# A change to a kernel

A Trainium2 kernel in raw Bass. Each change is traced through the code before it is run; then its result is given, and at the end why.

## The inputs

From the reference program:

~~~python
D_MODEL = 1024
BATCH = 1
SEQ = 512
DEPTH = 1
HEAD_DIM = 64
DIL_CONFIGS = ((128, 1), (512, 4), (2048, 16))
N_DIL_GROUPS = 3
DIL_HEADS = 4
DIL_WIDTH = DIL_HEADS * HEAD_DIM
MOBA_HEADS = 8
MOBA_WIDTH = MOBA_HEADS * HEAD_DIM
MOBA_BLOCK = 256
MOBA_TOPK = 3
MOBA_QCHUNK = 16
RMS_EPS = 1e-6
NEG_INF = -1e30
SPLIT_SIZES = (N_DIL_GROUPS * 3 * DIL_WIDTH, DIL_WIDTH, 3 * MOBA_WIDTH, MOBA_WIDTH, D_MODEL, D_MODEL)
IN_COLS = N_DIL_GROUPS * 3 * DIL_WIDTH + DIL_WIDTH + 4 * MOBA_WIDTH + 2 * D_MODEL
kernel_name = 'hybrid_dilated_moba_gated'
_drawn_inputs = setup_inputs
def setup_inputs(seed: int = 0) -> dict:
    key = jax.random.key(seed)
    ks = jax.random.split(key, 8)
    x = jax.random.normal(ks[0], (BATCH, SEQ, D_MODEL), jnp.float32)
    norm_g = 1.0 + 0.05 * jax.random.normal(ks[1], (DEPTH, D_MODEL), jnp.float32)
    w_in = jax.random.normal(ks[2], (DEPTH, D_MODEL, IN_COLS), jnp.float32) * D_MODEL ** -0.5
    b_merge = 0.1 * jax.random.normal(ks[3], (DEPTH, 2 * D_MODEL), jnp.float32)
    w_pa = jax.random.normal(ks[4], (DEPTH, DIL_WIDTH, D_MODEL), jnp.float32) * DIL_WIDTH ** -0.5
    w_pb = jax.random.normal(ks[5], (DEPTH, MOBA_WIDTH, D_MODEL), jnp.float32) * MOBA_WIDTH ** -0.5
    w_out = jax.random.normal(ks[6], (DEPTH, D_MODEL, D_MODEL), jnp.float32) * D_MODEL ** -0.5
    final_g = 1.0 + 0.05 * jax.random.normal(ks[7], (D_MODEL,), jnp.float32)
    return {'x': x, 'norm_g': norm_g, 'w_in': w_in, 'b_merge': b_merge,
            'w_pa': w_pa, 'w_pb': w_pb, 'w_out': w_out, 'final_g': final_g}
def setup_inputs(seed=0):
    import zlib
    import numpy as np
    out = dict(_drawn_inputs(seed))
    spreads = {}
    factors = {'norm_g': 3.942, 'b_merge': 8.0}
    for name, (base, spread) in spreads.items():
        noise = np.random.default_rng([zlib.crc32(name.encode()), seed]).standard_normal(out[name].shape)
        drawn = base * np.exp(spread * noise) if base else spread * noise
        out[name] = jnp.asarray(drawn.astype(out[name].dtype))
    for name, factor in factors.items():
        out[name] = (out[name] * factor).astype(out[name].dtype)
    return out
~~~

## The kernel

This version passes the check below. Parts that the changes do not touch are left out, as marked.

~~~python
from contextlib import ExitStack
import concourse.bass as bass
from concourse import mybir
import numpy as np
F32 = mybir.dt.float32
F32R = mybir.dt.float32r
I32 = mybir.dt.int32
ALU = mybir.AluOpType
ACT = mybir.ActivationFunctionType
AX = mybir.AxisListType
P = 128
SEQ = 512
D = 1024
TT = SEQ // P
KT_D = D // P
HD = 64
HU = 4
UW = HU * HD
EPS = 1e-6
BIG = 1e32
BAND, QUAD, HEX, FULL = range(4)
UNITS = [BAND, QUAD, HEX, FULL, FULL]
RESIDUE = (QUAD, HEX)
NU = len(UNITS)
NH = NU * HU
NDIL = 3
DIL = [1, 4, 16]
C_A = NDIL * 3 * UW
C_ZA = C_A
C_B = C_ZA + UW
C_ZB = C_B + 3 * 2 * UW
C_RA = C_ZB + 2 * UW
C_RB = C_RA + D
def slopes(n):
    return [float(np.float32(2.0 ** (-8.0 * (i + 1) / n))) for i in range(n)]
SLOPE = slopes(NDIL * HU) + slopes(2 * HU)
CHUNKS = []
# ... lines 38 to 44 left out
ND = D // P
for j in range(ND // 2):
    CHUNKS += [("ra", C_RA + 256 * j), ("rb", C_RB + 256 * j), ("y", 256 * j)]
NS = 2 * len(CHUNKS)
OUT_AT = len(CHUNKS) - 3
LOADS = [("w", c) for c in range(OUT_AT)] + [("out", 0), ("out", 1)] + \
        [("w", c) for c in range(OUT_AT, len(CHUNKS))] + [("out", 2), ("out", 3)]
NRAW = 3
FIRST_K = 4
HALVED = 2
WARM = 14
NRING = 4
SKEW = 8
APART = 64
RING = 2 * (2 * KT_D * P + APART)
LOAD_OF = {item: n for n, item in enumerate(LOADS)}
def step_kind(n):
    return CHUNKS[n // 2][0]
def unit_step(u, kind, j):
    return 2 * [c[0] for c in CHUNKS[:3 * (u + 1)]].index(kind, 3 * u) + j
def stacks_before(n):
    return 2 * sum(1 for m in range(n) if stacks(m))
def k_stacks_before(n):
    return 2 * sum(1 for m in range(n) if stacks(m) and step_kind(m) == "k")
def q_stacks_before(n):
    return 2 * sum(1 for m in range(n) if stacks(m) and step_kind(m) == "q")
def pbank(n):
    return n % 2
def stacks(n):
    return n < 6 * NU and step_kind(n) in "kq"
def last_user(n):
    return max([m for m in range(n) if m % 2 == n % 2 and step_kind(m) != "y"], default=None)
def in_residues(n):
    return n < 6 * NU and step_kind(n) == "v" and UNITS[n // 6] in (QUAD, HEX)
def residue_values_before(n):
    return sum(1 for m in range(n) if in_residues(m))
def taken_count(n):
    return sum(1 for m in range(n + 1)
               if m % 2 == n % 2 and step_kind(m) != "y" and not stacks(m) and not in_residues(m))
def ysteps(n):
    return sum(1 for m in range(n) if step_kind(m) == "y")
def fills(kind):
    if kind == FULL:
        return [(0, P * (i + 1), [(i, 0, 0, P * (i + 1))]) for i in range(TT)]
    if kind == BAND:
        return [(P, 512, [(0, P, 0, P), (1, 256, 0, 256)]),
                (0, 512, [(2, 0, P, 256), (3, 256, 2 * P, 256)])]
    return [(0, 256, [(i, 256 * (i % 2), P * i, P) for i in (2 * f, 2 * f + 1)]) for f in range(2)]
def prow(kind):
    if kind == FULL:
        return [(P * i * (i + 1) // 2, P * (i + 1)) for i in range(TT)]
    if kind == BAND:
        return [(P, P), (256, 256), (512, 256), (768, 256)]
    return [(P * i, P) for i in range(TT)]
def pfill(kind, f):
    if kind == FULL:
        return P * f * (f + 1) // 2
    return 256 * f if kind in RESIDUE else 512 * f
def blocks(kind):
    out = []
    for i, (at, n) in enumerate(prow(kind)):
        for b in range(n // P):
            kt = b if kind == FULL else (i - n // P + 1 + b if kind == BAND else i)
            out.append((i, kt, at + P * b))
    return sorted(out, key=lambda b: b[1]) if kind == FULL else out
T_KEYS = []
for _kt in range(TT):
    T_KEYS.append((sum(n for _, n in T_KEYS), max(SEQ - P * _kt, 256)))
T_ZERO = T_KEYS[-1][0]
T_FILL = 4 * P
T_WIDE = 3 * T_FILL
def minima(kind):
    if kind == FULL:
        return [(i, 1, i) for i in range(TT)]
    if kind == BAND:
        return [(0, 1, 0), (1, 1, 0), (2, 2, 1)]
    return [(0, TT, 1)]
GROUPS = [(i, 512 * e, 512) for i in range(TT) for e in range(2)]
GROUPS[-1:] = [(TT - 1, 512, 256), (TT - 1, 768, 256)]
def groups_of(i):
    return [g for g, (tile, _, _) in enumerate(GROUPS) if tile == i]
class Head:
    pass
HEADS = []
# ... lines 129 to 138 left out
TURN_BANK = []
# ... lines 140 to 143 left out
def bank_turns(b, fill):
    return TURN_BANK[:fill].count(b)
def scores_slot(h):
    return 6 * (h // HU + 1) + h % HU
SCORES = {scores_slot(h): h for h in range(NH)}
TURNS = {scores_slot(h) + 1: h for h in range(NH)}
VALUES = {scores_slot(h) + 2: h for h in range(NH)}
MISC = []
COEF = scores_slot(NDIL * HU - 1) + 2
COEF_END = COEF + 5
SCALED = [COEF + 6, COEF + 6, COEF + 7]
NTURN = 2
MISC += [(COEF + 7 + 2 * g + c, (c, g)) for g in range(NTURN) for c in range(2)]
LAST_MISC = scores_slot(NH - 1) + 2
GATED = [(LAST_MISC, "a", 0), (LAST_MISC, "b", 0), (LAST_MISC, "b", 1),
         (LAST_MISC + 1, "a", 1), (LAST_MISC + 1, "b", 2), (LAST_MISC + 1, "b", 3)]
def gated_in(slot):
    return [n for n, g in enumerate(GATED) if g[0] == slot]
def hybrid_layer_program(nc, x, norm_g, w_in, b_merge, w_pa, w_pb, w_out, final_g, out):
    stats_dram = nc.dram_tensor("stats_by_position", (SEQ, NDIL * 8), F32, kind="Internal").ap()
    top = ExitStack()
    with top:
        def sb(name, shape, dt, stack=top):
            return stack.enter_context(nc.sbuf_tensor(name, shape, dt))
        def sem(name):
            return top.enter_context(nc.semaphore(name))
# ... lines 170 to 181 left out
        d_hex = sb("d_hex", [P, P], F32)
        ident = sb("ident", [P, P], F32)
        vecs = sb("vecs", [24, P], F32)
        gb = sb("gb", [P, 24], F32)
        hbias = sb("hbias", [P, 16], F32)
        ss = sb("ss", [P, TT], F32)
        ss_part = sb("ss_part", [P, 2], F32)
        out_ss = sb("out_ss", [P, len(GROUPS)], F32)
        unread = sb("unread", [P, 1], F32)
        var = sb("var", [P, TT], F32)
        rvar = sb("rvar", [P, TT], F32)
        mean = sb("mean", [P, len(GROUPS)], F32)
        rms = sb("rms", [P, TT], F32)
        rstd = sb("rstd", [P, 2 * TT], F32)
        dstack = ExitStack()
        d_full = sb("d_full", [P, 512], F32, dstack)
        d_band = sb("d_band", [P, 512], F32, dstack)
        dstack.close()
        fg = sb("fg", [P, D], F32)
        hstack = ExitStack()
        hT_hi = sb("hT_hi", [P, KT_D, SEQ], F32R, hstack)
        hT_lo = sb("hT_lo", [P, KT_D, SEQ], F32R, hstack)
        xstack = ExitStack()
        xs = sb("xs", [P, TT, D], F32, xstack)
        squares = sb("squares", [P, TT, D], F32, xstack)
        xstack.close()
        astack = ExitStack()
        probs = sb("probs", [P, 2, 1280], F32, astack)
        KTs = sb("KTs", [P, HU, 2, SEQ], F32R, astack)
        QTs = sb("QTs", [P, HU, SEQ], F32R, astack)
        with ExitStack() as stack:
            V_even = sb("V_even", [P, TT, UW], F32, stack)
# ... lines 214 to 249 left out
        ps = top.enter_context(nc.psum_tensor("ps", [P, 8, 512], F32))
        def ybank(n):
            return SB if ysteps(n) % 2 == 0 else TB
        SB, TB, PVB, MB = 2, 4, 6, 7
        TURN_BANKS = [TB, TB + 1, MB]
        OUT_BANKS = [6, 7, 0, 1, 2, 3, 4, 5, 6]
        x_in = [sem(f"x_in{i}") for i in range(TT)]
        vec_in = sem("vec_in")
        fg_in = sem("fg_in")
        raw_in = [sem(f"raw_in{i}") for i in range(NRAW)]
        first_half_in = [sem(f"first_half_in{i}") for i in range(2)]
        const_step = sem("const_step")
        consts_ready = sem("consts_ready")
        squared = sem("squared")
        act_chain = sem("act_chain")
        dve_chain = sem("dve_chain")
        var_ready = sem("var_ready")
        rstd_ready = sem("rstd_ready")
        x_scaled = sem("x_scaled")
        x_scaled_low = sem("x_scaled_low")
        first_hi = sem("first_hi")
        first_lo = sem("first_lo")
        vecs_turned = sem("vecs_turned")
        gb_ready = sem("gb_ready")
        x_turned = sem("x_turned")
        hT_hi_ready = sem("hT_hi_ready")
# ... lines 276 to 327 left out
        w_in_t = w_in.rearrange("(k p) c -> p k c", p=P)
        w_pa_t = w_pa.rearrange("(k p) c -> p k c", p=P)
        w_pb_t = w_pb.rearrange("(k p) c -> p k c", p=P)
        w_out_t = w_out.rearrange("(k p) c -> p k c", p=P)
        x_t = x.rearrange("b (n p) d -> p (b n) d", p=P)
        out_t = out.rearrange("b (n p) d -> p (b n) d", p=P)
        def raw_waits(item, half=0):
            if item == ("w", 0):
                return first_half_in[half], 16
            n = LOAD_OF[item]
            count = 0
            for m in range(n % NRAW, n + 1, NRAW):
                k, c = LOADS[m]
                count += 0 if m == 0 else 32 if k == "w" and CHUNKS[c][0] == "y" else 16
            return raw_in[n % NRAW], count
        def halves_before(n):
            return (2 * sum(1 for k, _ in LOADS[:n + 1] if k == "w"),
                    2 * sum(1 for k, _ in LOADS[:n + 1] if k == "out"))
        def raw_half(n):
            slot = LOAD_OF[("w", n // 2)] % NRAW
            kt = 6 if step_kind(n) == "y" else KT_D
            return raw[:, slot, 0:kt * 256].rearrange("p (k c) -> p k c", k=kt)[:, :, P * (n % 2):P * (n % 2) + P], kt
        def ring_at(n):
            return KT_D * P * (n % NRING) + APART * (n % NRING // 2) + (SKEW if step_kind(n) == "v" else 0)
        def ring(t, n, kt):
            at = ring_at(n)
            return t[:, at:at + kt * P].rearrange("p (k c) -> p k c", k=kt)
        def raw_out(k):
            return raw[:, LOAD_OF[("out", k // 2)] % NRAW, D * (k % 2):D * (k % 2) + D]
        def wo(part, k):
            a, b = (wo_a_hi, wo_b_hi) if part == "hi" else (wo_a_lo, wo_b_lo)
            return a[:, k, :] if k < 5 else b[:, k - 5, :]
        def pair_ring(t, n):
            at = ring_at(n // 2 * 2)
            return t[:, at:at + 2 * KT_D * P].rearrange("p (j c) -> p j c", j=2)
        def residue_order(kind, t):
            return t if kind in (BAND, FULL) else t.rearrange("p (i r) -> p r i", r=TT)
        def residue_major(kind, t):
            return t if kind in (BAND, FULL) else t.rearrange("p (r i) -> p r i", r=TT)
        def nmin(h, i, n=1):
            if h.unit < NDIL:
                return stats[:, i:i + n, 8 * h.unit + h.local]
            return fmin[:, h.n - NDIL * HU, i:i + n]
        def row_sum(h, i):
            if h.unit < NDIL:
                return stats[:, i, 8 * h.unit + HU + h.local:8 * h.unit + HU + h.local + 1]
            return fsum[:, h.n - NDIL * HU, i:i + 1]
        def split_values(u):
            return V_split_odd if u % 2 else V_split_even
        def v_steps_before(n):
            return sum(1 for m in range(n) if step_kind(m) == "v" and UNITS[m // 6] == FULL)
        def turned_columns(t, f):
            t = t[:, T_FILL * f:T_FILL * f + T_FILL]
            return t if f < 2 else t.rearrange("p (a b c) -> p a b c", a=2, b=2)[:, :, 0, :]
        def halves(e):
            return slice(HD * e, HD * e + HD), slice(HD - HD * e, 2 * HD - HD * e)
        def before_in_place(n):
            last = HEADS[HU * (n // 6 - 1) + 2 * (n % 2) + 1]
            return last.s0 + len(last.fills)
        def turn_taken_wait(eng, fill):
            b = TURN_BANK[fill]
            eng.wait_ge(turn_taken[b], bank_turns(b, fill + 1))
        def proj_taken_wait(eng, n):
            if stacks(n) and step_kind(n) == "k":
                eng.wait_ge(k_low, k_stacks_before(n) + 2)
            elif stacks(n):
                eng.wait_ge(stacked, q_stacks_before(n) + 2)
            elif in_residues(n):
                eng.wait_ge(v_rows_ready, residue_values_before(n) + 1)
            else:
                eng.wait_ge(proj_taken[pbank(n)], taken_count(n))
        block = top.enter_context(nc.Block())
        @block.sync
        def _(sp):
            for i in range(TT):
                sp.dma_start(xs[:, i, :], x_t[:, i, :]).then_inc(x_in[i], 16)
            def place_values(u):
                V = V_odd if u % 2 else V_even
                sp.wait_ge(v_rows_ready, 2 * u)
                sp.wait_ge(valued, HU * (u - 1))
                for t in range(TT):
                    sp.dma_start(V[32 * t:32 * t + 32, :, :],
                                 V_rows[:, t, :]).then_inc(v_placed, 16)
            def copy_keys(n):
                j = n % 2
                for e in range(2):
                    same, other = halves(e)
                    sp.wait_ge(k_low, k_stacks_before(n) + e + 1)
                    heads = KTs[:, 2 * j + e, :, :].bitcast(F32)
                    sp.dma_start(heads[other, :, :], heads[same, :, :]).then_inc(k_copied[j], 16)
            for n, (k, c) in enumerate(LOADS):
                for m in range(6 * NU):
# ... lines 420 to 424 left out
                if n == NRAW:
                    sp.wait_ge(first_lo, 1)
                if n >= NRAW:
                    ring_n, out_n = halves_before(n - NRAW)
                    sp.wait_ge(hi_ready, ring_n)
                    sp.wait_ge(lo_ready, ring_n)
                    if out_n:
                        sp.wait_ge(wo_hi_ready, out_n)
                        sp.wait_ge(wo_lo_ready, out_n)
                slot, s = raw[:, n % NRAW, :], raw_in[n % NRAW]
                if k == "out":
                    sp.dma_start(slot.rearrange("p (k c) -> p k c", k=2), w_out_t[:, 2 * c:2 * c + 2, :]).then_inc(s, 16)
                elif CHUNKS[c][0] == "y":
                    at = CHUNKS[c][1]
                    dst = slot[:, 0:6 * 256].rearrange("p (k c) -> p k c", k=6)
                    sp.dma_start(dst[:, 0:2, :], w_pa_t[:, :, at:at + 256]).then_inc(s, 16)
                    sp.dma_start(dst[:, 2:6, :], w_pb_t[:, :, at:at + 256]).then_inc(s, 16)
                else:
                    at = CHUNKS[c][1]
                    dst = slot.rearrange("p (k c) -> p k c", k=KT_D)
                    if n == 0:
                        sp.dma_start(dst[:, :, 0:P], w_in_t[:, :, at:at + P]).then_inc(first_half_in[0], 16)
                        sp.dma_start(dst[:, :, P:256], w_in_t[:, :, at + P:at + 256]).then_inc(first_half_in[1], 16)
                    else:
                        sp.dma_start(dst, w_in_t[:, :, at:at + 256]).then_inc(s, 16)
            sp.wait_ge(masked, _s)
            sp.dma_start(fg[:, :], final_g.partition_broadcast(P)).then_inc(fg_in, 16)
            sp.wait_ge(projected, NS - 2)
            for i in range(2):
                sp.dma_start(res[:, i, :], x_t[:, i, :]).then_inc(res_in[i], 16)
            for i in range(TT):
                for e, g in ((0, groups_of(i)[0]), (1, groups_of(i)[-1])):
                    half = slice(512 * e, 512 * e + 512)
                    sp.wait_ge(out_done, g + 1)
                    sp.dma_start(out_t[:, i, half], weighted[:, i % 2, half]).then_inc(stored[i % 2], 16)
                if i + 2 < TT:
                    sp.wait_ge(res_squared, groups_of(i)[-1] + 1)
                    sp.wait_ge(weighed, groups_of(i)[-1] + 1)
                    sp.dma_start(res[:, i % 2, :], x_t[:, i + 2, :]).then_inc(res_in[i % 2], 16)
            for b in range(2):
                sp.wait_ge(stored[b], 16 * TT)
        @block.gpsimd
        def _(pool):
            steps = [0]
            def link(ins):
                ins.then_inc(const_step, 1)
                steps[0] += 1
                pool.wait_ge(const_step, steps[0])
            link(nc.gpsimd.memset(ident[:], 0.0))
            nc.gpsimd.affine_select(out=ident[:], in_=ident[:], compare_op=ALU.not_equal, fill=1.0, base=0,
                                    pattern=[[-1, P]], channel_multiplier=1).then_inc(consts_ready, 1)
            pool.wait_ge(consts_ready, 1)
            def lows(n):
                pool.wait_ge(hi_ready, n + 1)
                s, count = raw_waits(("w", n // 2), n % 2)
                pool.wait_ge(s, count)
                if n >= NRING:
                    pool.wait_ge(projected, n - 2)
                src, kt = raw_half(n)
                nc.gpsimd.tensor_tensor(ring(w_lo, n, kt), src, ring(w_hi, n, kt).bitcast(F32),
                                        ALU.subtract).then_inc(lo_ready, 1)
# ... lines 486 to 498 left out
            link(nc.gpsimd.affine_select(out=d_quad[:], in_=d_quad[:], compare_op=ALU.is_ge, fill=BIG, base=0,
                                         pattern=[[-1, P]], channel_multiplier=1))
            nc.gpsimd.iota(d_hex[:].bitcast(I32), [[-1, P]], base=0, channel_multiplier=1).then_inc(consts_ready, 1)
            pool.wait_ge(consts_ready, 2)
            src, kt = raw_half(0)
            hi, lo = ring(w_hi, 0, kt), ring(w_lo, 0, kt)
            low_k, high_k = slice(0, FIRST_K), slice(FIRST_K, KT_D)
            pool.wait_ge(first_half_in[0], 16)
            nc.gpsimd.tensor_copy(hi[:, low_k, :], src[:, low_k, :]).then_inc(first_hi, 1)
            nc.gpsimd.tensor_copy(hi[:, high_k, :], src[:, high_k, :]).then_inc(hi_ready, 1)
            pool.wait_ge(hi_ready, 1)
            nc.gpsimd.tensor_tensor(lo[:, high_k, :], src[:, high_k, :], hi[:, high_k, :].bitcast(F32),
                                    ALU.subtract).then_inc(lo_ready, 1)
            pool.wait_ge(first_half_in[1], 16)
            src, kt = raw_half(1)
            nc.gpsimd.tensor_copy(ring(w_hi, 1, kt), src).then_inc(hi_ready, 1)
            def normalise(h):
                pool.wait_ge(frec_ready, h.n - NDIL * HU + 1)
                for i, (at, n) in enumerate(h.rows):
                    row = probs[:, h.n % 2, at:at + n]
                    nc.gpsimd.tensor_tensor(row, row, frec[:, h.n - NDIL * HU, i:i + 1].broadcast_to([P, n]),
                                            ALU.mult).then_inc(normed, 1)
            def scale_group(g):
                pool.wait_ge(values_taken, HU * (g + 1))
                pool.wait_ge(coef_ready, NDIL)
                o = o_dil[:, g, :, :].rearrange("p t (h c) -> p (t h) c", c=HD)
                c = coef[:, TT * g:TT * g + TT, :].rearrange("p t h -> p (t h)")
                nc.gpsimd.tensor_tensor(o, o, c.unsqueeze(2).broadcast_to([P, TT * HU, HD]),
                                        ALU.mult).then_inc(o_scaled, 1)
            def add_residue_groups():
                quad, hexa = (o_dil[:, g, :, :].rearrange("p t c -> p (t c)") for g in (QUAD, HEX))
                pool.wait_ge(o_scaled, NDIL)
                nc.gpsimd.tensor_tensor(quad, quad, hexa, ALU.add).then_inc(o_scaled, 1)
            for n in range(1, NS):
                if n - 2 in TURNS and HEADS[TURNS[n - 2]].kind == FULL:
# ... lines 534 to 539 left out
                    add_residue_groups()
        @block.tensor
        def _(pe):
            pe.wait_ge(consts_ready, 1)
            for _ in range(WARM):
                pe.matmul(ps[:, 0, 0:P], ident[:, :], ident[:, :], start=True, stop=True)
            for i in range(TT):
                if i < HALVED:
                    pe.wait_ge(x_scaled, i + 1)
                else:
                    pe.wait_ge(x_scaled_low, i - HALVED + 1)
                for k in range(KT_D):
                    if i >= HALVED and k == KT_D // 2:
                        pe.wait_ge(x_scaled, i + 1)
                    if i == 1 and k == 7:
                        pe.wait_ge(gb_ready, 1)
                    last = pe.transpose(ps[:, k, P * i:P * i + P], xs[:, i, P * k:P * k + P], ident[:, :])
                    if i == TT - 1:
                        last.then_inc(x_turned, 1)
                if i == 0:
                    pe.wait_ge(vec_in, 32)
                    pe.transpose(ps[:, 7, SEQ - 24:SEQ], vecs[:, :], ident[0:24, 0:24]).then_inc(vecs_turned, 1)
            def weights_wait(n):
                pe.wait_ge(hi_ready, n + 1)
                pe.wait_ge(lo_ready, n + 1)
            def term(out, k, kts, wh, wl, hh, hl, hh_count=0):
                if hh_count:
                    pe.wait_ge(hT_hi_ready, hh_count)
                pe.matmul(out, wh, hh, start=(k == 0), stop=False)
                pe.matmul(out, wl, hh, start=False, stop=False)
                if hh_count:
                    pe.wait_ge(hT_lo_ready, hh_count)
                return pe.matmul(out, wh, hl, start=False, stop=(k == kts - 1))
            def step_pieces(n):
# ... lines 574 to 593 left out
                def column_tile(k):
                    if n == 1 and k == 0:
                        pe.wait_ge(hT_lo_ready, 2)
                    if n == 0 and k == 0:
                        pe.wait_ge(hT_lo_ready, 1)
                    if n == 0 and k == FIRST_K:
                        weights_wait(0)
                    last = term(ps[:, pbank(n), :], k, KT_D, ring(w_hi, n, KT_D)[:, k, :],
                                ring(w_lo, n, KT_D)[:, k, :], hT_hi[:, k, :], hT_lo[:, k, :],
                                hh_count=k + 1 if n == 0 else 0)
                    if k == KT_D - 1:
                        last.then_inc(projected, 1)
                def value_rows(i, ks):
                    t = 2 * (n % 2) + i
                    for k in ks:
                        hh, hl = (h[:, k, P * t:P * t + P] for h in (hT_hi, hT_lo))
                        wh, wl = (pair_ring(w, n)[:, :, P * k:P * k + P] for w in (w_hi, w_lo))
                        o = ps[:, pbank(n), UW * i:UW * i + UW].rearrange("p (j c) -> p j c", j=2)
                        pe.matmul(o, hh, wh, start=(k == 0), stop=False)
                        pe.matmul(o, hl, wh, start=False, stop=False)
                        last = pe.matmul(o, hh, wl, start=False, stop=(k == KT_D - 1))
                    if i == 1 and ks[-1] == KT_D - 1:
                        last.then_inc(projected, 1)
                def branches(ks):
                    for k in ks:
                        b = k >= 2
                        last = term(ps[:, ybank(n) + b, :], k - 2 * b, 4 if b else 2, ring(w_hi, n, 6)[:, k, :],
                                    ring(w_lo, n, 6)[:, k, :], gat_hi[:, k, :], gat_lo[:, k, :])
                    if ks[-1] == 5:
                        last.then_inc(projected, 1)
# ... lines 624 to 633 left out
            def turn_misc(m, c, g):
                if m:
                    pe.wait_ge(misc_taken, m)
                if third_begun[0]:
                    pe.wait_ge(turn_taken[2], third_begun[0])
                misc_begun[0] += 1
                pe.wait_ge(o_scaled, 1 if g == BAND else NDIL + 1)
                for t in range(TT):
                    last = pe.transpose(ps[:, MB, P * t:P * t + P], o_dil[:, g, t, P * c:P * c + P], ident[:, :])
                last.then_inc(misc_ready, 1)
# ... lines 644 to 679 left out
            def values(h):
# ... lines 681 to 698 left out
                V = V_odd if h.unit % 2 else V_even
# ... lines 700 to 758 left out
        def _(act):
            def highs(n):
                s, count = raw_waits(("w", n // 2), n % 2)
                act.wait_ge(s, count)
                if n == 2:
                    act.wait_ge(hi_ready, 2)
                if n >= NRING:
                    act.wait_ge(projected, n - 2)
                src, kt = raw_half(n)
                nc.scalar.copy(ring(w_hi, n, kt), src).then_inc(hi_ready, 1)
            def wo_highs(k):
                s, count = raw_waits(("out", k // 2))
                act.wait_ge(s, count)
                if k == 0:
                    act.wait_ge(gated_lo, 6)
                    act.wait_ge(gated_hi, 6)
                if k == 5:
                    act.wait_ge(projected, NS - 2)
                nc.scalar.copy(wo("hi", k), raw_out(k)).then_inc(wo_hi_ready, 1)
            act.dma_start(vecs[0:8, :], norm_g.rearrange("l (k p) -> (l k) p", p=P)).then_inc(vec_in, 16)
            act.dma_start(vecs[8:24, :], b_merge.rearrange("l (k p) -> (l k) p", p=P)).then_inc(vec_in, 16)
            act.wait_ge(consts_ready, 1)
            nc.scalar.activation(unread[:], ident[:, 0:1], ACT.Sqrt)
            def square_rows(i, n):
                act.wait_ge(x_in[i], 16)
                nc.scalar.activation(squares[:, i, 0:n], xs[:, i, 0:n], ACT.Square,
                                     accum_out=ss[:, i:i + 1]).then_inc(squared, 1)
            def root(i):
                act.wait_ge(var_ready, i + 1)
                nc.scalar.activation(rstd[:, i:i + 1], rvar[:, i:i + 1], ACT.Sqrt).then_inc(rstd_ready, 1)
            def scale_low_half(i):
                act.wait_ge(rstd_ready, i + 1)
                half = xs[:, i, 0:D // 2]
                nc.scalar.activation(half, half, ACT.Copy, scale=rstd[:, i:i + 1]).then_inc(x_scaled_low, 1)
            for i in range(HALVED):
                square_rows(i, D)
                root(i)
            square_rows(2, D)
            square_rows(3, D // 2)
            for i in range(HALVED, TT):
                root(i)
            for i in range(HALVED, TT):
                scale_low_half(i)
            act.wait_ge(gb_ready, 1)
            for k in range(KT_D):
                act.wait_ge(x_turned, k + 1)
                nc.scalar.activation(hT_hi[:, k, :], ps[:, k, :], ACT.Copy,
                                     scale=gb[:, k:k + 1]).then_inc(hT_hi_ready, 1)
            def take_step(n):
                kind = step_kind(n)
                u, j = n // 6, n % 2
                src = ps[:, pbank(n), :]
                if kind in ("k", "q", "v"):
# ... lines 812 to 814 left out
                    if kind in "kq":
                        for e in range(2):
                            same, _ = halves(e)
                            dst = KTs[same, 2 * j + e, 0, :] if kind == "k" else QTs[same, 2 * j + e, :]
                            nc.scalar.activation(residue_major(UNITS[u], dst), residue_order(UNITS[u], src[same, :]),
                                                 ACT.Copy,
                                                 scale=HD ** -0.5 if kind == "q" else 1.0).then_inc(split_hi, 1)
                    else:
                        if UNITS[u] == FULL:
# ... lines 824 to 826 left out
                        elif UNITS[u] == BAND:
                            V = V_odd if u % 2 else V_even
# ... lines 829 to 834 left out
                elif kind == "z":
                    act.wait_ge(projected, n + 1)
                    nc.scalar.activation(zf[:, n - NZ0, :], src, ACT.Tanh, scale=0.5).then_inc(z_tanh, 1)
                elif kind in ("ra", "rb"):
                    act.wait_ge(projected, n + 1)
# ... lines 840 to 845 left out
                    nc.scalar.activation(gate[:, 2 * b + j, :], src, ACT.Tanh, scale=0.5,
                                         bias=hbias[:, 8 * b + c:8 * b + c + 1]).then_inc(proj_taken[pbank(n)], 1)
            def take_turns(h):
                for f in range(h.tfills):
                    if h.kind == FULL:
# ... lines 851 to 854 left out
                        if f == 2:
                            src = src.rearrange("p (a c) -> p a c", a=2)
                        nc.scalar.copy(dst, src).then_inc(turned_hi, 1)
                    elif (h.t0 + f) % 2 == 0:
                        act.wait_ge(turned, h.t0 + f + 1)
# ... lines 860 to 864 left out
            def exps(h, between):
                for i, (at, n) in enumerate(h.rows):
                    k = [a <= i < a + c for a, c, _ in h.minima].index(True)
                    act.wait_ge(min_ready, h.m0 + k + 1)
                    row = probs[:, h.n % 2, at:at + n]
                    nc.scalar.activation(row, row, ACT.Exp, bias=nmin(h, i), scale=-1.0,
                                         accum_out=row_sum(h, i)).then_inc(exp_ready, 1)
                    if i == 1:
                        between()
            def take_o_lows(h):
                act.wait_ge(valued, h.n + 1)
                if h.n > NDIL * HU:
                    act.wait_ge(values_taken, h.n)
                nc.scalar.copy(o_lows[:, :], ps[HD:2 * HD, PVB, :]).then_inc(o_lows_ready, 1)
            def by_position(g):
                return stats_dram.rearrange("(n p) c -> p n c" if DIL[g] == 1 else "(p n) c -> p n c", p=P)
            def store_stats(g):
                act.wait_ge(exp_ready, TT * HU * (g + 1))
                cols = slice(8 * g, 8 * g + 8)
                act.dma_start(by_position(g)[:, :, cols], stats[:, :, cols]).then_inc(stats_out, 16)
            def load_stats():
                act.wait_ge(stats_out, 16 * NDIL)
                for g in range(NDIL):
                    dst = stats3[:, TT * g:TT * g + TT, :, :].rearrange("p n g c -> p n (g c)")
                    act.dma_start(dst, by_position(g)).then_inc(stats_in, 16)
            def merged_high(n):
                d = ysteps(n)
                act.wait_ge(merged, d + 1)
                nc.scalar.copy(mrg_hi[:, d, :], ysum[:, d % 2, :]).then_inc(mrg_hi_ready, 1)
# ... lines 894 to 932 left out
            for i in range(TT):
                for g in groups_of(i):
                    _, at, n = GROUPS[g]
                    act.wait_ge(res_added, g + 1)
                    nc.scalar.activation(ps[:, OUT_BANKS[g], 0:n], res[:, i % 2, at:at + n],
                                         ACT.Square, accum_out=out_ss[:, g:g + 1]).then_inc(res_squared, 1)
                act.wait_ge(out_mean, groups_of(i)[-1] - i)
                act.wait_ge(res_squared, groups_of(i)[-1] + 1)
                nc.scalar.activation(rms[:, i:i + 1], out_ss[:, g:g + 1], ACT.Sqrt, scale=1.0 / D,
                                     bias=mean[:, g - 1:g]).then_inc(out_rms, 1)
        @block.vector
        def _(dve):
            chain = [0]
            def link(ins):
                ins.then_inc(dve_chain, 1)
                chain[0] += 1
                dve.wait_ge(dve_chain, chain[0])
            def scale_rows(i, at):
                dve.wait_ge(rstd_ready, i + 1)
                nc.vector.tensor_scalar(xs[:, i, at:], xs[:, i, at:], rstd[:, i:i + 1], None,
                                        ALU.mult).then_inc(x_scaled, 1)
            def variance(i):
                dve.wait_ge(squared, i + 1)
                link(nc.vector.tensor_scalar(var[:, i:i + 1], ss[:, i:i + 1], 1.0 / D, EPS, ALU.mult, ALU.add))
                nc.vector.reciprocal(rvar[:, i:i + 1], var[:, i:i + 1]).then_inc(var_ready, 1)
            def turn_vectors():
                dve.wait_ge(vecs_turned, 1)
                link(nc.vector.tensor_copy(gb[:], ps[:, 7, SEQ - 24:SEQ]))
                nc.vector.tensor_scalar(hbias[:], gb[:, 8:24], 0.5, None, ALU.mult).then_inc(gb_ready, 1)
            for i in range(HALVED):
                variance(i)
                scale_rows(i, 0)
            turn_vectors()
            last, high = TT - 1, slice(D // 2, D)
            dve.wait_ge(x_in[last], 16)
            link(nc.vector.scalar_tensor_tensor(out=squares[:, last, high], in0=xs[:, last, high], scalar=1.0,
                                                in1=xs[:, last, high], op0=ALU.mult, op1=ALU.mult,
                                                accum_out=ss_part[:, 0:1]))
            nc.vector.tensor_scalar(ss_part[:, 1:2], ss_part[:, 0:1], 1.0 / D, EPS, ALU.mult,
                                    ALU.add).then_inc(dve_chain, 1)
            chain[0] += 1
            variance(last - 1)
            dve.wait_ge(dve_chain, chain[0])
            dve.wait_ge(squared, last + 1)
            link(nc.vector.scalar_tensor_tensor(out=var[:, last:TT], in0=ss[:, last:TT], scalar=1.0 / D,
                                                in1=ss_part[:, 1:2], op0=ALU.mult, op1=ALU.add))
            nc.vector.reciprocal(rvar[:, last:TT], var[:, last:TT]).then_inc(var_ready, 1)
            for i in range(HALVED, TT):
                scale_rows(i, D // 2)
            dve.wait_ge(first_hi, 1)
            src, kt = raw_half(0)
            nc.vector.tensor_tensor(ring(w_lo, 0, kt)[:, 0:FIRST_K, :], src[:, 0:FIRST_K, :],
                                    ring(w_hi, 0, kt)[:, 0:FIRST_K, :].bitcast(F32),
                                    ALU.subtract).then_inc(first_lo, 1)
            for k in range(KT_D):
# ... lines 988 to 991 left out
            def wo_lows(k):
                dve.wait_ge(wo_hi_ready, k + 1)
                nc.vector.tensor_tensor(wo("lo", k), raw_out(k), wo("hi", k).bitcast(F32),
                                        ALU.subtract).then_inc(wo_lo_ready, 1)
# ... lines 996 to 1009 left out
            def take_step(n):
# ... lines 1011 to 1018 left out
                elif kind == "z":
                    z = zf[:, n - NZ0, :]
                    dve.wait_ge(z_tanh, n - NZ0 + 1)
                    nc.vector.scalar_tensor_tensor(out=z, in0=z, scalar=1.0, in1=ps[:, pbank(n), :],
                                                   op0=ALU.add, op1=ALU.mult).then_inc(proj_taken[pbank(n)], 1)
            def take_misc(m, c, g):
                dve.wait_ge(misc_ready, m + 1)
                src, acc = ps[:, MB, :], dil_T[:, c, :]
                if g == 0:
                    nc.vector.tensor_copy(acc, src).then_inc(misc_taken, 1)
                else:
                    dve.wait_ge(misc_taken, m)
                    acc = residue_order(g, acc)
                    nc.vector.tensor_tensor(acc, residue_major(g, src), acc, ALU.add).then_inc(misc_taken, 1)
            def gate_dilated(c):
                m = [at for _, at in MISC].index((c, NTURN - 1))
                dve.wait_ge(misc_taken, m + 1)
                proj_taken_wait(dve, NZ0 + c)
                nc.vector.tensor_tensor(zf[:, c, :], dil_T[:, c, :], zf[:, c, :], ALU.mult).then_inc(dil_gated, 1)
            def gate_moba(c):
                dve.wait_ge(values_taken, NDIL * HU + 2 * c + 2)
                proj_taken_wait(dve, NZ0 + 2 + c)
                z = zf[:, 2 + c, :]
                nc.vector.tensor_tensor(z, o_full[:, c, :], z, ALU.mult).then_inc(moba_gated, 1)
            def recips(h):
                n = h.n - NDIL * HU
                dve.wait_ge(exp_ready, TT * (h.n + 1))
                nc.vector.reciprocal(frec[:, n, :], fsum[:, n, :]).then_inc(frec_ready, 1)
            def gated_lows(n):
                _, w, c = GATED[n]
                t = c if w == "a" else 2 + c
                dve.wait_ge(gated_hi, n + 1)
                nc.vector.tensor_tensor(gat_lo[:, t, :], zf[:, t, :], gat_hi[:, t, :].bitcast(F32),
                                        ALU.subtract).then_inc(gated_lo, 1)
# ... lines 1053 to 1093 left out
            def min_rows(h, k):
                i, n, f = h.minima[k]
                dve.wait_ge(masked, h.s0 + f + 1)
                at, w = h.rows[i]
                src = probs[:, h.n % 2, at:at + n * w].rearrange("p (i c) -> p i c", i=n)
                nc.vector.tensor_reduce(nmin(h, i, n), src, AX.X, ALU.min).then_inc(min_ready, 1)
            def softmax_in(h, between):
                k = 0
                for f in range(len(h.fills)):
                    mask_fill(h, f)
                    if f == min(1, len(h.fills) - 1):
                        between()
                    while k < len(h.minima) and h.minima[k][2] < f:
                        min_rows(h, k)
                        k += 1
                while k < len(h.minima):
                    min_rows(h, k)
                    k += 1
            def take_values(h):
                if h.unit < NDIL:
                    dve.wait_ge(valued, h.n + 1)
                    nc.vector.tensor_copy(o_dil[:, h.unit, :, HD * h.local:HD * h.local + HD],
                                          ps[:, PVB, 0:UW].rearrange("p (t c) -> p t c", t=TT)
                                          ).then_inc(values_taken, 1)
                else:
                    dve.wait_ge(o_lows_ready, h.n - NDIL * HU + 1)
                    dst = o_full[h.part:h.part + HD, (h.n - NDIL * HU) // 2, :]
                    nc.vector.tensor_tensor(dst, ps[0:HD, PVB, :], o_lows[:, :], ALU.add).then_inc(values_taken, 1)
            def coef_begin():
                dve.wait_ge(stats_in, 16 * NDIL)
                m = [stats3[:, :, g, 0:HU] for g in range(NDIL)]
                link(nc.vector.tensor_tensor(gmin[:], m[0], m[1], ALU.min))
                link(nc.vector.tensor_tensor(gmin[:], gmin[:], m[2], ALU.min))
                nc.vector.tensor_tensor(gdif[:], gmin[:].unsqueeze(2).broadcast_to([P, NDIL * TT, NDIL, HU]),
                                        stats3[:, :, :, 0:HU], ALU.subtract).then_inc(gdif_ready, 1)
            def coef_end():
                dve.wait_ge(gexp_ready, 1)
                link(nc.vector.tensor_tensor(gsum[:], gexp[:], stats3[:, :, :, HU:2 * HU], ALU.mult))
                link(nc.vector.tensor_tensor(gtot[:], gsum[:, :, 0, :], gsum[:, :, 1, :], ALU.add))
                link(nc.vector.tensor_tensor(gtot[:], gtot[:], gsum[:, :, 2, :], ALU.add))
                link(nc.vector.reciprocal(grec[:], gtot[:]))
                for g in range(NDIL):
                    r = slice(TT * g, TT * g + TT)
                    nc.vector.tensor_tensor(coef[:, r, :], gexp[:, r, g, :], grec[:, r, :],
                                            ALU.mult).then_inc(coef_ready, 1)
# ... lines 1139 to 1230 left out
_INS = ["x", "norm_g", "w_in", "b_merge", "w_pa", "w_pb", "w_out", "final_g"]
_FLAT = {"w_in", "w_pa", "w_pb", "w_out"}
def kernel(**inputs):
# ... lines 1234 to 1237 left out
    for name in _INS:
# ... lines 1239 to 1242 left out
        args.append(nc.dram_tensor(f"in_{name}", a.shape, mybir.dt.from_np(a.dtype), kind="ExternalInput").ap())
    out = nc.dram_tensor("out_0", (1, SEQ, D), F32, kind="ExternalOutput").ap()
# ... lines 1245 to 1248 left out
~~~

## The check

Each version is built for the chip and then run in the instruction-level simulator with its race detector on. The run must end, and the outputs must be finite and agree with the reference within bounds. A version can fail by a data race, a semaphore race, a deadlock, NaN or inf, wrong values, a read of memory that it has not written, or a refusal by the build. The simulator fills memory that was never written with NaN and refuses most reads of bytes that still belong to an earlier tile.

## Change 1, to the kernel above

~~~diff
--- before.py
+++ after.py
@@ -51,7 +51,6 @@
         [("w", c) for c in range(OUT_AT, len(CHUNKS))] + [("out", 2), ("out", 3)]
 NRAW = 3
 FIRST_K = 4
-HALVED = 2
 WARM = 14
 NRING = 4
 SKEW = 8
@@ -185,11 +184,10 @@
         gb = sb("gb", [P, 24], F32)
         hbias = sb("hbias", [P, 16], F32)
         ss = sb("ss", [P, TT], F32)
-        ss_part = sb("ss_part", [P, 2], F32)
+        ss_part = sb("ss_part", [P, 2 * TT], F32)
         out_ss = sb("out_ss", [P, len(GROUPS)], F32)
         unread = sb("unread", [P, 1], F32)
         var = sb("var", [P, TT], F32)
-        rvar = sb("rvar", [P, TT], F32)
         mean = sb("mean", [P, len(GROUPS)], F32)
         rms = sb("rms", [P, TT], F32)
         rstd = sb("rstd", [P, 2 * TT], F32)
@@ -204,6 +202,7 @@
         xstack = ExitStack()
         xs = sb("xs", [P, TT, D], F32, xstack)
         squares = sb("squares", [P, TT, D], F32, xstack)
+        diag = sb("diag", [P, TT, P], F32, xstack)
         xstack.close()
         astack = ExitStack()
         probs = sb("probs", [P, 2, 1280], F32, astack)
@@ -257,16 +256,15 @@
         vec_in = sem("vec_in")
         fg_in = sem("fg_in")
         raw_in = [sem(f"raw_in{i}") for i in range(NRAW)]
-        first_half_in = [sem(f"first_half_in{i}") for i in range(2)]
+        first_in = [sem(f"first_in{i}") for i in range(3)]
         const_step = sem("const_step")
         consts_ready = sem("consts_ready")
         squared = sem("squared")
         act_chain = sem("act_chain")
         dve_chain = sem("dve_chain")
-        var_ready = sem("var_ready")
-        rstd_ready = sem("rstd_ready")
-        x_scaled = sem("x_scaled")
-        x_scaled_low = sem("x_scaled_low")
+        part_ready = sem("part_ready")
+        rms_ready = sem("rms_ready")
+        diag_ready = sem("diag_ready")
         first_hi = sem("first_hi")
         first_lo = sem("first_lo")
         vecs_turned = sem("vecs_turned")
@@ -332,8 +330,6 @@
         x_t = x.rearrange("b (n p) d -> p (b n) d", p=P)
         out_t = out.rearrange("b (n p) d -> p (b n) d", p=P)
         def raw_waits(item, half=0):
-            if item == ("w", 0):
-                return first_half_in[half], 16
             n = LOAD_OF[item]
             count = 0
             for m in range(n % NRAW, n + 1, NRAW):
@@ -443,8 +439,9 @@
                     at = CHUNKS[c][1]
                     dst = slot.rearrange("p (k c) -> p k c", k=KT_D)
                     if n == 0:
-                        sp.dma_start(dst[:, :, 0:P], w_in_t[:, :, at:at + P]).then_inc(first_half_in[0], 16)
-                        sp.dma_start(dst[:, :, P:256], w_in_t[:, :, at + P:at + 256]).then_inc(first_half_in[1], 16)
+                        for m, ks in enumerate((slice(0, FIRST_K), slice(FIRST_K, KT_D))):
+                            sp.dma_start(dst[:, ks, 0:P], w_in_t[:, ks, at:at + P]).then_inc(first_in[m], 16)
+                        sp.dma_start(dst[:, :, P:256], w_in_t[:, :, at + P:at + 256]).then_inc(first_in[2], 16)
                     else:
                         sp.dma_start(dst, w_in_t[:, :, at:at + 256]).then_inc(s, 16)
             sp.wait_ge(masked, _s)
@@ -503,13 +500,14 @@
             src, kt = raw_half(0)
             hi, lo = ring(w_hi, 0, kt), ring(w_lo, 0, kt)
             low_k, high_k = slice(0, FIRST_K), slice(FIRST_K, KT_D)
-            pool.wait_ge(first_half_in[0], 16)
+            pool.wait_ge(first_in[0], 16)
             nc.gpsimd.tensor_copy(hi[:, low_k, :], src[:, low_k, :]).then_inc(first_hi, 1)
+            pool.wait_ge(first_in[1], 16)
             nc.gpsimd.tensor_copy(hi[:, high_k, :], src[:, high_k, :]).then_inc(hi_ready, 1)
             pool.wait_ge(hi_ready, 1)
             nc.gpsimd.tensor_tensor(lo[:, high_k, :], src[:, high_k, :], hi[:, high_k, :].bitcast(F32),
                                     ALU.subtract).then_inc(lo_ready, 1)
-            pool.wait_ge(first_half_in[1], 16)
+            pool.wait_ge(first_in[2], 16)
             src, kt = raw_half(1)
             nc.gpsimd.tensor_copy(ring(w_hi, 1, kt), src).then_inc(hi_ready, 1)
             def normalise(h):
@@ -544,16 +542,12 @@
             for _ in range(WARM):
                 pe.matmul(ps[:, 0, 0:P], ident[:, :], ident[:, :], start=True, stop=True)
             for i in range(TT):
-                if i < HALVED:
-                    pe.wait_ge(x_scaled, i + 1)
-                else:
-                    pe.wait_ge(x_scaled_low, i - HALVED + 1)
+                pe.wait_ge(diag_ready, i + 1)
                 for k in range(KT_D):
-                    if i >= HALVED and k == KT_D // 2:
-                        pe.wait_ge(x_scaled, i + 1)
-                    if i == 1 and k == 7:
+                    if i == TT - 1 and k == KT_D - 1:
                         pe.wait_ge(gb_ready, 1)
-                    last = pe.transpose(ps[:, k, P * i:P * i + P], xs[:, i, P * k:P * k + P], ident[:, :])
+                    last = pe.matmul(ps[:, k, P * i:P * i + P], xs[:, i, P * k:P * k + P], diag[:, i, :],
+                                     start=True, stop=True)
                     if i == TT - 1:
                         last.then_inc(x_turned, 1)
                 if i == 0:
@@ -779,26 +773,15 @@
             act.dma_start(vecs[8:24, :], b_merge.rearrange("l (k p) -> (l k) p", p=P)).then_inc(vec_in, 16)
             act.wait_ge(consts_ready, 1)
             nc.scalar.activation(unread[:], ident[:, 0:1], ACT.Sqrt)
-            def square_rows(i, n):
+            for i in range(TT):
+                low = slice(0, D // 2)
                 act.wait_ge(x_in[i], 16)
-                nc.scalar.activation(squares[:, i, 0:n], xs[:, i, 0:n], ACT.Square,
+                nc.scalar.activation(squares[:, i, low], xs[:, i, low], ACT.Square,
                                      accum_out=ss[:, i:i + 1]).then_inc(squared, 1)
-            def root(i):
-                act.wait_ge(var_ready, i + 1)
-                nc.scalar.activation(rstd[:, i:i + 1], rvar[:, i:i + 1], ACT.Sqrt).then_inc(rstd_ready, 1)
-            def scale_low_half(i):
-                act.wait_ge(rstd_ready, i + 1)
-                half = xs[:, i, 0:D // 2]
-                nc.scalar.activation(half, half, ACT.Copy, scale=rstd[:, i:i + 1]).then_inc(x_scaled_low, 1)
-            for i in range(HALVED):
-                square_rows(i, D)
-                root(i)
-            square_rows(2, D)
-            square_rows(3, D // 2)
-            for i in range(HALVED, TT):
-                root(i)
-            for i in range(HALVED, TT):
-                scale_low_half(i)
+                act.wait_ge(squared, i + 1)
+                act.wait_ge(part_ready, i + 1)
+                nc.scalar.activation(var[:, i:i + 1], ss[:, i:i + 1], ACT.Sqrt, scale=1.0 / D,
+                                     bias=ss_part[:, TT + i:TT + i + 1]).then_inc(rms_ready, 1)
             act.wait_ge(gb_ready, 1)
             for k in range(KT_D):
                 act.wait_ge(x_turned, k + 1)
@@ -947,38 +930,27 @@
                 ins.then_inc(dve_chain, 1)
                 chain[0] += 1
                 dve.wait_ge(dve_chain, chain[0])
-            def scale_rows(i, at):
-                dve.wait_ge(rstd_ready, i + 1)
-                nc.vector.tensor_scalar(xs[:, i, at:], xs[:, i, at:], rstd[:, i:i + 1], None,
-                                        ALU.mult).then_inc(x_scaled, 1)
-            def variance(i):
-                dve.wait_ge(squared, i + 1)
-                link(nc.vector.tensor_scalar(var[:, i:i + 1], ss[:, i:i + 1], 1.0 / D, EPS, ALU.mult, ALU.add))
-                nc.vector.reciprocal(rvar[:, i:i + 1], var[:, i:i + 1]).then_inc(var_ready, 1)
-            def turn_vectors():
-                dve.wait_ge(vecs_turned, 1)
-                link(nc.vector.tensor_copy(gb[:], ps[:, 7, SEQ - 24:SEQ]))
-                nc.vector.tensor_scalar(hbias[:], gb[:, 8:24], 0.5, None, ALU.mult).then_inc(gb_ready, 1)
-            for i in range(HALVED):
-                variance(i)
-                scale_rows(i, 0)
-            turn_vectors()
-            last, high = TT - 1, slice(D // 2, D)
-            dve.wait_ge(x_in[last], 16)
-            link(nc.vector.scalar_tensor_tensor(out=squares[:, last, high], in0=xs[:, last, high], scalar=1.0,
-                                                in1=xs[:, last, high], op0=ALU.mult, op1=ALU.mult,
-                                                accum_out=ss_part[:, 0:1]))
-            nc.vector.tensor_scalar(ss_part[:, 1:2], ss_part[:, 0:1], 1.0 / D, EPS, ALU.mult,
-                                    ALU.add).then_inc(dve_chain, 1)
-            chain[0] += 1
-            variance(last - 1)
-            dve.wait_ge(dve_chain, chain[0])
-            dve.wait_ge(squared, last + 1)
-            link(nc.vector.scalar_tensor_tensor(out=var[:, last:TT], in0=ss[:, last:TT], scalar=1.0 / D,
-                                                in1=ss_part[:, 1:2], op0=ALU.mult, op1=ALU.add))
-            nc.vector.reciprocal(rvar[:, last:TT], var[:, last:TT]).then_inc(var_ready, 1)
-            for i in range(HALVED, TT):
-                scale_rows(i, D // 2)
+            def square_rows(i):
+                high = slice(D // 2, D)
+                dve.wait_ge(x_in[i], 16)
+                link(nc.vector.scalar_tensor_tensor(out=squares[:, i, high], in0=xs[:, i, high], scalar=1.0,
+                                                    in1=xs[:, i, high], op0=ALU.mult, op1=ALU.mult,
+                                                    accum_out=ss_part[:, i:i + 1]))
+                nc.vector.tensor_scalar(ss_part[:, TT + i:TT + i + 1], ss_part[:, i:i + 1], 1.0 / D, EPS, ALU.mult,
+                                        ALU.add).then_inc(part_ready, 1)
+            def root_diagonal(i):
+                dve.wait_ge(rms_ready, i + 1)
+                link(nc.vector.reciprocal(rstd[:, i:i + 1], var[:, i:i + 1]))
+                nc.vector.tensor_scalar(diag[:, i, :], ident[:, :], rstd[:, i:i + 1], None,
+                                        ALU.mult).then_inc(diag_ready, 1)
+            dve.wait_ge(consts_ready, 1)
+            for i in range(TT):
+                square_rows(i)
+                root_diagonal(i)
+                if i == 1:
+                    dve.wait_ge(vecs_turned, 1)
+                    link(nc.vector.tensor_copy(gb[:], ps[:, 7, SEQ - 24:SEQ]))
+                    nc.vector.tensor_scalar(hbias[:], gb[:, 8:24], 0.5, None, ALU.mult).then_inc(gb_ready, 1)
             dve.wait_ge(first_hi, 1)
             src, kt = raw_half(0)
             nc.vector.tensor_tensor(ring(w_lo, 0, kt)[:, 0:FIRST_K, :], src[:, 0:FIRST_K, :],
~~~

### Trace

1. The hunks in order:
- `HALVED` goes.
- `ss_part` becomes [P, 8], `rvar` goes, and `diag` [P, 4, 128] F32 joins `xstack`.
- `first_half_in[2]` becomes `first_in[3]`.
- Four norm semaphores become `part_ready`, `rms_ready`, `diag_ready`.
- `raw_waits` loses its ("w", 0) case.
- Load 0 becomes three DMAs, and Pool waits follow them.
- PE replaces each x transpose by a matmul against `diag`. The `gb_ready` wait moves from i=1, k=7 to i=3, k=7.
- ACT squares the low halves and takes roots into `var`.
- DVE squares the high halves, takes reciprocals, builds `diag`, and copies `gb` from bank 7 after i=1.

2. Space and overlay. Does `diag` land on live data? `xs` and `squares` take 16384 B each, and `diag` 2048 B, so the region ends at 34816 B. After `xstack.close()`, `probs` takes 10240, `KTs` 16384 and `QTs` 8192, also 34816 B in all. `diag` therefore lies under `QTs` head 3 if offsets are consecutive, and the peak does not grow. The first printed `QTs` writer is ACT in `take_step`, fed by a projection. Its wait lines are left out, but it reads a projection that PE issues after every `diag` matmul, and the Trainium skill's page "TensorE: Matmul & The Clock Gate" has matmuls complete in program order. The printed lines show no fault here.

3. First weights. DMA 0 fills k 0..3, DMA 1 k 4..7, DMA 2 columns 128..255. Pool waits `first_in[0]` before copying `low_k`, `first_in[1]` before `high_k`, and `first_in[2]` before step 1. DVE reads low `src` after `first_hi`, which follows `first_in[0]`. Each semaphore has one DMA, so 16 means all landed.

4. `raw_waits(("w", 0), 1)` now gives `raw_in[0]`, 0, because m=0 contributes 0. Does `lows(1)` read too early? It first does `pool.wait_ge(hi_ready, n + 1)`, value 2. The second increment comes from Pool's own copy, issued after `first_in[2]`. That orders the bytes. A zero wait is met trivially. For slot 0's next load, n=3, the count skips m=0 and gives 16, unchanged.

5. Norm arithmetic, i=0. ACT writes `ss[:,0]` over 512 columns and waits `squared` 1. DVE links the high sum into `ss_part[:,0]`, then writes column 4 as sum/1024+EPS, with `part_ready` 1. ACT waits for it and computes sqrt(ss/1024 + column 4) into `var[:,0]`. DVE waits `rms_ready` 1, links the reciprocal, and multiplies `ident` by it. Its `consts_ready` 1 wait covers `ident`. All values are written before use and finite. At i=3 the columns are 3 and 7, inside the 8.

6. Matmul meaning. `xs` block transposed times `diag` gives out[d, t] = x[t, d]·rstd[t], the former result. Both operands are F32 in SBUF and the output is 128 columns of one bank. Each has start=True and accumulates nothing later; clearing bits leaves other columns' data intact.

7. Can the new chain lock up? DVE at i=1 waits `vecs_turned`, which PE gives after i=0 with `diag_ready` 1 and `vec_in` 32. PE at i=3 waits `gb_ready`, which DVE gives inside trip i=1. ACT trip i needs `part_ready` i+1, given before DVE waits `rms_ready` i+1. There is no cycle.

8. Bank 7, data bytes. The vector transpose writes columns 488..511. x matmuls with k=7 write 128..255 at i=1, 256..383 at i=2 and 384..511 at i=3. Only i=3 overlaps, and its `pe.wait_ge(gb_ready, 1)` closes that byte hazard.

9. Bank 7, bank hazard. What orders PE's i=1, k=7 write against DVE's `tensor_copy(gb[:], ps[:, 7, SEQ - 24:SEQ])`? DVE raises `diag_ready` to 2, then waits `vecs_turned`, then reads bank 7. PE waits only `diag_ready` 2, then issues k=0..7, and k=7 writes `ps[:, 7, 128:256]`. The increment to 2 precedes the DVE read, so it does not order the read before the write. `vecs_turned` precedes the i=1 matmuls, so it does not order the write before the read. The removed i=1, k=7 wait on `gb_ready` was exactly this edge. Both accesses cover all four quadrants. The Trainium skill's page "PSUM — Partial Sum Buffer" calls for guarding by bank and quadrant rather than by address, since a PE write and a VectorE read at disjoint columns still collide.

10. Does a likely timing keep them apart? DVE's read follows closely after `diag`, while PE has seven matmuls before k=7. Overlap in a given run may not occur, but no semaphore forbids it. At i=2, PE waits `diag_ready` 3, which DVE gives after the linked `gb` copy, so that trip is ordered. The unguarded pair is i=1 only.

11. Other banks. ACT reads bank k after `x_turned` k+1, while PE may still write bank k+1: different banks. Bank 0 warm-up matmuls are on PE's own queue. `squares` halves are disjoint between ACT and DVE, and both finish before `diag_ready` 4 through `rms_ready` and DVE's links.

12. Weighing. Arithmetic, first-use order and the new waits hold. The one fault found is bank 7 between PE's i=1, k=7 matmul and DVE's `gb` copy, unordered in either direction. A detector that goes by ordering at bank granularity should report it; one that needs overlap in time might let it through. The forecast is a data race of the PSUM bank kind, with doubt left for that timing.

Verdict before the run: it fails with a data race (chance of passing: 36 in 100).

### Result

The version failed with a data race.

~~~text
PsumBankConflict: PSUM bank conflict (core 0): DVE READ(ps) and the earlier PE WRITE(ps) both use PSUM bank 7, partitions 0-31, and nothing orders them: the earlier instruction is PE instruction #31 and engine DVE is only synchronized with PE instructions through #23.
Prior Instruction I-608 :  PE Matmult out=[dt.float32@ps_set+3712:[[4096, 128], [1, 128]]] in=[dt.float32@diag_set+128:[[512, 128], [1, 128]], dt.float32@xs_set+1920:[[4096, 128], [1, 128]]] start_tensor_calc=True stop_tensor_calc=True tile_size=(128, 128) tile_position=(0, 0) 
Current Instruction I-4290 : DVE TensorCopy wait:S[vecs_turned]>=1 out=[dt.float32@gb_set:[[24, 128], [1, 24]]] in=[dt.float32@ps_set+4072:[[4096, 128], [1, 24]]]  update:S[dve_chain]++1
~~~

## Trying a fix

Step 9: PE #31 is the i=1, k=7 matmul at ps+3712, bank 7; I-4290 is the DVE `gb` copy, ordered only through #23, the vector transpose behind `vecs_turned`. The `gb_ready` wait must return to i=1, where the first unordered bank 7 write stands.

~~~diff
--- before.py
+++ after.py
@@ -545,5 +545,5 @@
                 pe.wait_ge(diag_ready, i + 1)
                 for k in range(KT_D):
-                    if i == TT - 1 and k == KT_D - 1:
+                    if i == 1 and k == KT_D - 1:
                         pe.wait_ge(gb_ready, 1)
                     last = pe.matmul(ps[:, k, P * i:P * i + P], xs[:, i, P * k:P * k + P], diag[:, i, :],
~~~

PE now holds the i=1, k=7 matmul until `gb_ready` 1, which follows the linked bank 7 read; later k=7 matmuls inherit that order. The wait cannot lock up, since DVE needs only `vecs_turned` from PE's i=0 trip by then. No count or space changes. The remaining risk is a second fault behind this one, in left-out readers of the overlaid memory or in the values. Chance of passing: 90 in 100.

The patched version passed the check.

The run confirms that `gb_ready` back at i=1, k=7 removes the reported fault and that no other fails this check; the patched version was not run on a chip. It cures the fault by a real ordering. It gives up the later wait and the overlap of that matmul with DVE's `gb` and `hbias` work. "must return to i=1" is too strong: with DVE's `gb` copy moved under `if i == 0`, the read would come before the increment of `diag_ready` to 2, for which PE waits at i=1 (not run).

## Why change 1 failed

The rule that decides is the check's: two engines on one PSUM bank and the same partitions, one of them writing, need an ordering between them, even where the columns are disjoint. The Trainium skill's page "PSUM — Partial Sum Buffer" asks for an ordering by bank and quadrant, and for two reads as well. Before the change, `if i == 1 and k == 7:` with `pe.wait_ge(gb_ready, 1)` supplied it.

On a chip, if the two accesses overlap in time, that page gives `PSUM_COLLISION` and mostly wrong data for the reader, here `gb`. Whether they would overlap is not run.

The trace in hindsight. The forecast before the run was right. Step 9 decided it and holds: it named the pair and the removed wait, and the patched version passes with that wait back at i=1. The result settles step 10's doubt: the check goes by ordering, so a likely gap in time does not excuse the pair. Step 2 rested partly on left-out `take_step` lines and on consecutive offsets; the failing message did not test it, and the pass shows only that the check found no fault there.

To carry over. When a wait on a PSUM bank is moved to the trip whose columns overlap, check every earlier matmul into that bank against the other engine's read, by bank and quadrant. An increment issued before the read does not order the read.
